# A change to a kernel

A Trainium2 kernel in Tile for eight cores. Each change is traced through the code before it is run; then its result is given, and at the end why.

## The inputs

From the reference program:

~~~python
D_MODEL = 1024
BATCH = 1
SEQ = 256
DEPTH = 2
CHUNK = 64
EPS = 1e-6
HG_HEADS = 4
HG_DK = 128
HG_DV = 128
HG_WIDTH = HG_HEADS * HG_DV
SW_HEADS = 8
KV_HEADS = 2
GROUP = SW_HEADS // KV_HEADS
HEAD_DIM = 64
SW_WIDTH = SW_HEADS * HEAD_DIM
KV_WIDTH = KV_HEADS * HEAD_DIM
WINDOW = 128
W_CHUNKS = WINDOW // CHUNK
IN_WIDTH = 4 * HG_WIDTH + SW_WIDTH + 2 * KV_WIDTH + 2 * D_MODEL
D_FF = 3584
N_EXPERTS = 8
TOP_K = 2
N_DENSE = (DEPTH + 1) // 2
N_MOE = DEPTH // 2
PLE_DIM = 256
kernel_name = "hybrid_hgrn2_swa_moe_trunk"
_drawn_inputs = setup_float32
def setup_float32(seed: int = 0) -> dict:
    key = jax.random.key(0)
    ks = jax.random.split(key, 24)
    f32 = jnp.float32
    def nrm(k, shape, fan_in):
        return jax.random.normal(k, shape, f32) * fan_in ** -0.5
    def gain(k, shape):
        return 1.0 + 0.02 * jax.random.normal(k, shape, f32)
    return {
        "x": jax.random.normal(ks[0], (BATCH, SEQ, D_MODEL), f32),
        "p": jax.random.normal(ks[1], (DEPTH, BATCH, SEQ, PLE_DIM), f32),
        "lb_logits": jax.random.normal(ks[2], (DEPTH, HG_WIDTH), f32),
        "g_mix": gain(ks[3], (DEPTH, D_MODEL)),
        "w_in": nrm(ks[4], (DEPTH, D_MODEL, IN_WIDTH), D_MODEL),
        "q_norm": gain(ks[5], (DEPTH, HEAD_DIM)),
        "k_norm": gain(ks[6], (DEPTH, HEAD_DIM)),
        "sinks": 0.5 * jax.random.normal(ks[7], (DEPTH, SW_HEADS), f32),
        "hgrn_norm": gain(ks[8], (DEPTH, HG_WIDTH)),
        "w_pa": nrm(ks[9], (DEPTH, HG_WIDTH, D_MODEL), HG_WIDTH),
        "w_pb": nrm(ks[10], (DEPTH, SW_WIDTH, D_MODEL), SW_WIDTH),
        "w_o": nrm(ks[11], (DEPTH, D_MODEL, D_MODEL), D_MODEL),
        "g_ffn": gain(ks[12], (DEPTH, D_MODEL)),
        "w_dense_gate": nrm(ks[13], (N_DENSE, D_MODEL, D_FF), D_MODEL),
        "w_dense_up": nrm(ks[14], (N_DENSE, D_MODEL, D_FF), D_MODEL),
        "w_dense_down": nrm(ks[15], (N_DENSE, D_FF, D_MODEL), D_FF),
        "w_router": nrm(ks[16], (N_MOE, D_MODEL, N_EXPERTS), D_MODEL),
        "w_moe_gate": nrm(ks[17], (N_MOE, N_EXPERTS, D_MODEL, D_FF), D_MODEL),
        "w_moe_up": nrm(ks[18], (N_MOE, N_EXPERTS, D_MODEL, D_FF), D_MODEL),
        "w_moe_down": nrm(ks[19], (N_MOE, N_EXPERTS, D_FF, D_MODEL), D_FF),
        "g_ple": gain(ks[20], (DEPTH, D_MODEL)),
        "w_ple_gate": nrm(ks[21], (DEPTH, D_MODEL, D_MODEL), D_MODEL),
        "w_ple_up": nrm(ks[22], (DEPTH, PLE_DIM, D_MODEL), PLE_DIM),
    }
def setup_float32(seed=0):
    import zlib
    import numpy as np
    out = dict(_drawn_inputs(seed))
    spreads = {}
    factors = {'q_norm': 6.389, 'k_norm': 3.697, 'sinks': 8.0, 'g_ple': 8.0}
    for name, (base, spread) in spreads.items():
        noise = np.random.default_rng([zlib.crc32(name.encode()), seed]).standard_normal(out[name].shape)
        drawn = base * np.exp(spread * noise) if base else spread * noise
        out[name] = __import__('jax').numpy.asarray(drawn.astype(out[name].dtype))
    for name, factor in factors.items():
        out[name] = (out[name] * factor).astype(out[name].dtype)
    return out
def setup_inputs():
    return {k: jnp.asarray(v).astype(jnp.bfloat16) for k, v in setup_float32(0).items()}
~~~

## The kernel

This version passes the check below. Parts that the changes do not touch are left out, as marked.

~~~python
import numpy as np
from concourse import mybir
import concourse.bass as bass
A = mybir.AluOpType
AF = mybir.ActivationFunctionType
AX = mybir.AxisListType
BF = mybir.dt.bfloat16
F16 = mybir.dt.float16
F32 = mybir.dt.float32
G8 = [list(range(8))]
ALL = ("core_a", "core_b", "hbm")
HEAD = ("core_a", "core_b")
EPS = 1e-6
CAP = 96
# ... lines 15 to 37 left out
def _consts():
    t = np.arange(128)
    c = np.zeros((128, 8, 128), np.float16)
    m = np.zeros((128, 8, 128), np.float16)
    for l in range(7):
        h = 64 >> l
        blk = t // (2 * h)
        mid = blk * 2 * h + h
        up = t >= mid
        for tt in range(128):
            if up[tt]:
                c[mid[tt]:tt + 1, l, tt] = 1
            else:
                c[tt + 1:mid[tt], l, tt] = 1
        m[:, l, :] = (blk[:, None] == blk[None, :]) & (~up)[:, None] & up[None, :]
    c[:, 7, :] = t[:, None] <= t[None, :]
    m[:, 7, :] = np.eye(128)
    m *= 0.5
    crev = (t[:, None] > t[None, :]).astype(np.float16)
    tri = (t[:, None] <= t[None, :]).astype(np.float16)
    return c.reshape(128, 1024), m.reshape(128, 1024), np.concatenate([crev, tri, np.ones((128, 128), np.float16), np.eye(128, dtype=np.float16)], 1)
def kernel(tc, ins, outs):
    nc = tc.nc
    V, S, P, T, Y = nc.vector, nc.scalar, nc.gpsimd, nc.tensor, nc.sync
# ... lines 62 to 66 left out
    with ExitStack() as es:
        cst = es.enter_context(tc.sbuf_pool(name="cst", bufs=1))
# ... lines 69 to 71 left out
        gat = es.enter_context(tc.sbuf_pool(name="gat", bufs=1))
        tmp = es.enter_context(tc.sbuf_pool(name="tmp", bufs=1))
        psp = es.enter_context(tc.psum_pool(name="psp", bufs=8))
        def ps(dt=F32):
            return psp.tile([128, 512 if dt == F32 else 1024], dt, tag="ps", name="ps")
        paced = []
        hold = [None]
        pending = []
        SYNC = mybir.DependencyInfo(mybir.DependencyClass.Sync, mybir.DependencyReason.DATA)
        def ins_of(i):
            return getattr(i, "ins", i)
        def load(out, in_):
            inst = ins_of(Y.dma_start(out=out, in_=in_))
            if hold[0] is not None:
                tc.add_manual_dep(inst, hold[0].name, SYNC, reason="gate")
            elif len(paced) >= DEPTH_Q:
# ... lines 88 to 113 stand in the diff
        idb = cst.tile([128, 128], BF, name="idb")
        V.tensor_copy(idb[:], id16)
        onesf = cst.tile([128, 128], F32, name="onesf")
        V.memset(onesf[:], 1.0)
        mhalf = cst.tile([128, 4], F32, name="mhalf")
        V.memset(mhalf[:], -0.5)
        halves = cst.tile([128, 2], F32, name="halves")
        V.memset(halves[:, 0:1], 0.0)
# ... lines 122 to 127 stand in the diff
        S.dma_start(out=lbr[:], in_=ins["lb_logits"][:, :].partition_broadcast(128))
        W = [dict(), dict()]
        def load_win(l, between=None):
            w = ins["w_in"][l].rearrange("(k p) f -> p k f", p=128)
            d = W[l]
            def sec(nm, width):
                c = chunk()
                d["_" + nm] = c[:, 0:8 * width].rearrange("p (k f) -> p k f", k=8)
                d[nm] = c[:].rearrange("p (k s f) -> p k s f", k=8, s=2) if width == 256 else d["_" + nm]
            def put(nm, a, b, reg, off):
                load(d["_" + nm][:, :, a:b], w[:, :, bass.ds(reg + off, b - a)])
            r = [lambda: (sec("fi", 256), put("fi", 0, 128, head * 128, 512)),
                 lambda: put("fi", 128, 256, head * 128, 1024),
                 lambda: (sec("sw", 192), put("sw", 0, 64, pid * 64, 2048)),
                 lambda: put("sw", 64, 128, kvh * 64, 2560),
                 lambda: put("sw", 128, 192, kvh * 64, 2688)]
            if between is not None:
                r.append(between)
            r += [lambda: (sec("qg", 256), put("qg", 0, 128, head * 128, 0)),
                  lambda: put("qg", 128, 256, head * 128, 1536),
                  lambda: (sec("gt", 256), put("gt", 0, 128, pid * 128, 2816)),
                  lambda: put("gt", 128, 256, pid * 128, 3840)]
            return r
        def load_small(l):
            d = W[l]
            d["pa"] = wsm.tile([128, 4, 128], BF, name=f"pa{l}")
            d["pb"] = wsm.tile([128, 8, 128], BF, name=f"pb{l}")
            d["wo"] = wsm.tile([128, 8, 128], BF, name=f"wo{l}")
            r = [lambda: load(d["pa"][:], ins["w_pa"][l].rearrange("(k p) f -> p k f", p=128))]
            for par in range(2):
                r.append(lambda par=par: load(d["pb"][par * 64:par * 64 + 64], ins["w_pb"][l].rearrange("(k p) f -> p k f", p=64)))
            r.append(lambda: load(d["wo"][:], ins["w_o"][l].rearrange("(k p) f -> p k f", p=128)))
            return r
        def load_ple(l):
            d = W[l]
            d["pg"] = wsm.tile([128, 8, 128], BF, name=f"pg{l}")
            d["pu"] = wsm.tile([128, 2, 128], BF, name=f"pu{l}")
            d["p"] = wsm.tile([128, 2, 256], BF, name=f"p{l}")
            return [lambda: load(d["p"][:], ins["p"][l, 0].rearrange("(t p) f -> p t f", p=128)),
                    lambda: load(d["pu"][:], ins["w_ple_up"][l].rearrange("(k p) f -> p k f", p=128)),
                    lambda: load(d["pg"][:], ins["w_ple_gate"][l].rearrange("(k p) f -> p k f", p=128))]
        cmat = cst.tile([128, 1024], F16, name="cmat")
        mask = cst.tile([128, 1024], F16, name="mask")
        qkg_b = cst.tile([128, 2, 2, 64], BF, name="qkg_b")
        snk_b = cst.tile([128, 2, 1], BF, name="snk_b")
        wr_b = cst.tile([128, 8], BF, name="wr_b")
        def load_consts():
            load(cmat[:], nc.inline_tensor(c_np, name="cmat_c")[:])
            load(qkg_b[:, :, 0, :], ins["q_norm"][:, :].partition_broadcast(128))
            load(qkg_b[:, :, 1, :], ins["k_norm"][:, :].partition_broadcast(128))
            load(snk_b[:], ins["sinks"][:, :].partition_broadcast(128))
            load(mask[:], nc.inline_tensor(m_np, name="mask_c")[:])
        for fn in load_win(0, load_consts):
            fn()
        load(wr_b[:], ins["w_router"][0])
        for fn in load_small(0):
            fn()
        fg = [chunk(), chunk()]
        fu = [chunk(), chunk()]
        for i in range(2):
            for nm, tl in (("w_dense_gate", fg), ("w_dense_up", fu)):
                src = ins[nm][0].rearrange("(k p) f -> p k f", p=128)
                load(tl[i][:, 0:1792].rearrange("p (k f) -> p k f", k=4), src[:, 4 * i:4 * i + 4, :])
        fd = [chunk(), chunk()]
# ... lines 192 to 199 stand in the diff
        dsrc = ins["w_moe_down"][0, 0].rearrange("(k p) f -> p k f", p=128)
        def moe_chunk(lst, src, kk):
            c = chunk()
            load(c[:].rearrange("p (k f) -> p k f", k=kk), src)
# ... lines 204 to 212 stand in the diff
        sgm = cst.tile([128, 8, 18], F32, name="sgm")
        cc = es.enter_context(tc.collective(replica_groups=G8, sems=NSEM, shared_outs=[t[:] for t in xb + sgs + [sgm, ob]]))
        free_sems = list(cc.sems)
        turn = [0]
        def next_buf():
            turn[0] += 1
            return xb[(turn[0] - 1) % 3][:].rearrange("p (r f) -> p r f", r=8)
        def send(out, in_, pat="R p f -> S p R f", a2a=False):
# ... lines 221 to 226 stand in the diff
        V.tensor_copy(gcol[:], gps[:, 0:24])
        gmix1 = cst.tile([128, 1], F32, name="gmix1")
        V.tensor_copy(gmix1[:], gcol[:, bass.ds(pid + 8, 1)])
        kab = cst.tile([128, 2, 2], F32, name="kab")
# ... lines 231 to 241 stand in the diff
            V.tensor_copy(qkg[:, l, 1, :], qkg_b[:, l, 1, :])
        snk = cst.tile([128, 2], F32, name="snk")
        V.tensor_copy(snk[:], snk_b[:, :, 0])
        wr = cst.tile([128, 8], F32, name="wr")
# ... lines 246 to 263 stand in the diff
            T.matmul(bp[:, 0:256], ones16, dg[:].rearrange("p t f -> p (t f)"), start=True, stop=True)
            return bp
        def to_rb(bp):
# ... lines 267 to 269 left out
        xsl = tmp.tile([128, 2, 128], BF, tag="xsl", name="xsl")
        hT = gat.tile([128, 8, 256], F16, tag="hT", name="hT")
        for k2 in range(2):
            pt = ps(BF)
            for k in range(4):
                for tt in range(2):
                    T.transpose(pt[:, k * 256 + tt * 128:k * 256 + tt * 128 + 128], xt[:, tt, (k2 * 4 + k) * 128:(k2 * 4 + k + 1) * 128], idb[:])
            for k in range(4):
                kk = k2 * 4 + k
                if k % 2:
                    S.activation(hT[:, kk, :], pt[:, k * 256:(k + 1) * 256], AF.Copy, scale=gcol[:, kk:kk + 1])
                else:
                    V.tensor_scalar(hT[:, kk, :], pt[:, k * 256:(k + 1) * 256], gcol[:, kk:kk + 1], None, A.mult)
        ms, rt = rstd_of(ssq[:], 1024, 2, "x")
        scl = (ms, rt, token_diag(rt))
        V.tensor_copy(xsl[:], xt[:, :, bass.ds(pid * 128, 128)])
        pt = ps(BF)
        for tt in range(2):
# ... lines 288 to 290 left out
        def ple_up(l):
            pt = ps(BF)
# ... lines 293 to 295 left out
            pT = tmp.tile([128, 512], BF, tag="pT", name="pT")
            V.tensor_copy(pT[:], pt[:, 0:512])
            pp = ps()
            for kk in range(2):
                if l == 0:
                    T.matmul(pp[:, 0:256], W[l]["pu"][:, kk, :], pT[:, kk * 256:(kk + 1) * 256], start=kk == 0, stop=kk == 1)
            if l == 1:
                for tt in range(2):
                    for kk in range(2):
                        T.matmul(pp[:, tt * 128:(tt + 1) * 128], pT[:, kk * 256 + tt * 128:kk * 256 + tt * 128 + 128], W[l]["pu"][:, kk, :], start=kk == 0, stop=kk == 1)
# ... lines 306 to 315 stand in the diff
            sp = ps()
            for tt in range(2):
                T.matmul(sp[:, tt * width:tt * width + 1], sq[:, tt * 128:(tt + 1) * 128], onesf[:, 0:1], start=True, stop=True)
# ... lines 319 to 325 stand in the diff
            done = V.tensor_scalar(pay[:], x_sl[:], gc, None, A.mult)
            hg = next_buf()
            sg = sgs.pop(0)
            if data_first:
                send(hg, pay[:])
            st = stats_payload(x_sl, 1, nm)
# ... lines 332 to 338 stand in the diff
            ms, rt = rstd_of(s2[:], 1024, 2, "x")
            return hg, (ms, rt, token_diag(rt))
        def mixer(l, hT, scl, nl):
            w = W[l]
            ms, rt, dg = scl
# ... lines 344 to 351 stand in the diff
            fiw = w["fi"].rearrange("p k s f -> p k (s f)")
            fps = ps()
            for k in range(8):
                T.matmul(fps[:, 0:256], hown[:, k, :], fiw[:, k, :], start=k == 0, stop=k == 7)
            for k in range(8):
                T.matmul(fps[:, 256:512], hT[:, k, 0:128], fiw[:, k, :], start=k == 0, stop=k == 7)
            fv = fps[:].rearrange("p (t s f) -> p t s f", t=2, s=2)
            lf = tmp.tile([128, 2, 128], F16, tag="lf", name="lf")
            iv = tmp.tile([128, 2, 128], F16, tag="iv", name="iv")
            if l == 0:
                for t in range(2):
                    S.activation(lf[:, t, :], fv[:, t, 0, :], AF.Softplus, scale=nrt[:, t:t + 1])
            else:
                zb = tmp.tile([128, 2, 128], F32, tag="zb", name="zb")
                l1 = tmp.tile([128, 2, 128], F32, tag="l1", name="l1")
                for t in range(2):
                    V.scalar_tensor_tensor(zb[:, t, :], fv[:, t, 0, :], nrt[:, t:t + 1], lnlb[:], A.mult, A.subtract)
                    S.activation(l1[:, t, :], fv[:, t, 0, :], AF.Softplus, scale=nrt[:, t:t + 1])
                for t in range(2):
                    S.activation(zb[:, t, :], zb[:, t, :], AF.Softplus)
                    V.tensor_tensor(lf[:, t, :], l1[:, t, :], zb[:, t, :], A.subtract)
            sps = ps()
            for tt in range(2):
                for k in range(8):
                    T.matmul(sps[:, tt * 192:tt * 192 + 192], hT[:, k, tt * 128:(tt + 1) * 128], w["sw"][:, k, :], start=k == 0, stop=k == 7)
            qk = sps[:, 0:384].rearrange("p (t c) -> p t c", t=2)[:, :, 0:128]
            sq2 = tmp.tile([128, 2, 128], F32, tag="sq2", name="sq2")
            S.activation(sq2[:], qk, AF.Square)
            qps = ps()
            for i, (src, s) in enumerate((("fi", 0), ("qg", 0), ("qg", 1))):
# ... lines 382 to 387 stand in the diff
            V.tensor_tensor(zq[:], qps[:, 0:384].rearrange("p (a f) -> p a f", a=3), rbo[:].unsqueeze(1).broadcast_to([128, 3, 128]), A.mult)
            th = tmp.tile([128, 3, 128], F32, tag="sg", name="sg", bufs=1)
            S.activation(th[:], zq[:], AF.Tanh, scale=0.5)
            D = tmp.tile([128, 8, 128], F16, tag="D", name="D", bufs=1)
            for b in range(2):
                ep = ps()
                T.matmul(ep[:], lf[:, 0, :], cmat[:, b * 512:(b + 1) * 512], start=True, stop=True)
                S.activation(D[:, b * 4:b * 4 + 4, :].rearrange("p a f -> p (a f)"), ep[:], AF.Exp, scale=-1.0)
# ... lines 396 to 402 stand in the diff
                P.tensor_tensor(rq[:, s, :], ev[:, s, :], mhalf[:, 0:2], A.pow)
            qn = tmp.tile([128, 2, 2, 64], F32, tag="qn", name="qn")
            for tt in range(2):
# ... lines 406 to 411 stand in the diff
                    T.transpose(tp[0:64, s * 256 + tt * 128:s * 256 + tt * 128 + 128], qn[:, s, tt, :], idf[:])
            kk = tmp.tile([128, 128], F16, tag="kk", name="kk")
            V.tensor_scalar(kk[:], th[:, 0, :], kab[:, l, 0:1], kab[:, l, 1:2], A.mult, A.add)
            q = tmp.tile([128, 128], F16, tag="q", name="q")
            V.scalar_tensor_tensor(q[:], th[:, 1, :], 1.0, zq[:, 1, :], A.add, A.mult)
            qkT = tmp.tile([64, 512], F32, tag="qkT", name="qkT", bufs=1)
            S.activation(qkT[:, 0:256], tp[0:64, 0:256], AF.Copy)
            S.activation(qkT[:, 256:512], tp[0:64, 256:512], AF.Copy)
            sc = ps()
# ... lines 421 to 425 left out
            op = ps()
            def levels(b):
                nk = 4 - b
                V.tensor_tensor(Dk[:, 4 * b:4 * b + nk, :], D[:, 4 * b:4 * b + nk, :], kk[:].unsqueeze(1).broadcast_to([128, nk, 128]), A.mult)
                V.tensor_tensor(Dq[:, 4 * b:4 * b + 4, :], D[:, 4 * b:4 * b + 4, :], q[:].unsqueeze(1).broadcast_to([128, 4, 128]), A.mult)
                sp = ps()
                for i in range(4):
                    lv = b * 4 + i
                    if lv < 7:
                        T.matmul(sp[:, i * 128:(i + 1) * 128], Dk[:, lv, :], Dq[:, lv, :], start=True, stop=True)
                    else:
                        T.matmul(sp[:, i * 128:(i + 1) * 128], kk[:], q[:], start=True, stop=True)
                return sp
            def masked(b, sp):
                V.tensor_tensor(Sm[:, b * 512:(b + 1) * 512], sp[:], mask[:, b * 512:(b + 1) * 512], A.mult)
                for i in range(4):
                    T.matmul(op[:, 0:128], Sm[:, (4 * b + i) * 128:(4 * b + i + 1) * 128], iv[:, 0, :], start=b + i == 0, stop=False)
            sp0 = levels(0)
            for n in range(4):
# ... lines 445 to 447 left out
                elif n == 2:
                    for i in range(2):
                        T.matmul(scv[0:64, 1, i * 64:i * 64 + 64], qkT[:, 128:192], qkT[:, 384 - i * 64:448 - i * 64], start=True, stop=True)
# ... lines 451 to 463 stand in the diff
            V.tensor_tensor(mx[:, 8:10], mx[:, 0:2], rq[:, 0, :], A.mult)
            V.tensor_scalar(mx[:, 2:4], mx[:, 8:10], snk[:, l:l + 1], -1.0, A.max, A.mult)
            pr = tmp.tile([128, 2, 128], F16, tag="pr", name="pr")
            for j in range(2):
# ... lines 468 to 474 stand in the diff
            S.activation(kd[:], rp[:, 0:128], AF.Exp, scale=-1.0)
            kp = tmp.tile([128, 128], F32, tag="kp", name="kp")
            S.activation(kp[:], lf[:, 1, :], AF.Exp, scale=-1.0)
            V.tensor_scalar(kp[:], kp[:], -0.5, 0.5, A.mult, A.add)
            kd2 = tmp.tile([128, 128], F16, tag="kd2", name="kd2")
            V.scalar_tensor_tensor(kd2[:], kd[:], flag[:, 0:1], kp[:], A.mult, A.mult)
            T.matmul(rp[:, 128:256], kd2[:], iv[:, 1, :], start=True, stop=True)
            st = tmp.tile([128, 128], F16, tag="st", name="st")
            V.tensor_copy(st[:], rp[:, 128:256])
            T.matmul(op[:, 0:128], Dq[:, 7, :], st[:], start=False, stop=True)
            V.tensor_tensor(mx[:, 4:6], mx[:, 4:6], mx[:, 6:8], A.add)
# ... lines 486 to 488 left out
            pps = ps(F16)
            for j in range(2):
# ... lines 491 to 497 stand in the diff
            S.activation(pT[:], pps[:, 0:256], AF.Copy)
            pay = act.tile([128, 256], F16, tag="pay", name=f"ypay{l}", bufs=4)
            sq = tmp.tile([128, 128], F32, tag="osq", name="osq")
            so = tmp.tile([128, 2], F32, tag="so", name="so")
# ... lines 502 to 510 stand in the diff
            for n in range(4):
                b = 64 * (n % 2)
                j = n // 2
                T.matmul(yp[b:b + 64, j * 64:j * 64 + 64], v3[:, (0, 0, 1, 2)[n], :], pT[:, j * 128 + b:j * 128 + b + 64], start=True, stop=True)
            V.tensor_copy(pay[:, 128:256], yp[:, 0:128])
            dgo = tmp.tile([128, 128], F16, tag="dgo", name="dgo")
            V.tensor_scalar(dgo[:], id16, ro[:, 0:1], None, A.mult)
            T.matmul(op[:, 128:256], o16[:], dgo[:], start=True, stop=True)
            done = V.scalar_tensor_tensor(pay[:, 0:128], op[:, 128:256], ghalf[:, l:l + 1], gs[:], A.mult, A.mult)
# ... lines 520 to 525 stand in the diff
            S.activation(gtf, gtf, AF.Tanh, scale=0.5)
            pap = ps()
            for h in range(4):
                T.matmul(pap[:, 0:256], w["pa"][:, h, :], yg[:, 2 * h:2 * h + 2, 0:128], start=h == 0, stop=h == 3)
            pbp = [ps(), ps()]
# ... lines 531 to 535 left out
            V.scalar_tensor_tensor(m1[:], gt[:, 0, :], 1.0, pap[:, 0:256], A.add, A.mult)
            m2 = tmp.tile([128, 256], F32, tag="m2", name="m2")
            for par in range(2):
                vw = lambda a: a.rearrange("p (j r q) -> p j r q", j=2, r=2)[:, :, par, :]
                V.scalar_tensor_tensor(vw(m2[:]), vw(gt[:, 1, :]), 1.0, pbp[par][:, 0:128].rearrange("p (j q) -> p j q", j=2), A.add, A.mult)
            mp = act.tile([128, 256], F16, tag="pay", name=f"mpay{l}", bufs=4)
            done = V.tensor_tensor(mp[:], m1[:], m2[:], A.add)
# ... lines 543 to 549 stand in the diff
            return wp
        def reduce_scatter(part, done, x_sl, nm, nload):
            rx = next_buf()
# ... lines 553 to 559 stand in the diff
            x2 = act.tile([128, 256], F32, tag="xr", name="x2" + nm, bufs=3)
            V.tensor_tensor(x2[:], x_sl[:], rp[:, 0:256], A.add)
            return x2, pu
        def ple(l, x_sl, pu, nload):
            hT, (_, _, dg) = norm_gather(x_sl, gcol[:, 18 + l:19 + l], f"ple{l}", nload)
            pp = ps()
            for k in range(8):
                T.matmul(pp[:, 0:256], W[l]["pg"][:, k, :], hT[:, k, :], start=k == 0, stop=k == 7)
            rb = to_rb(token_bcast(dg))
            th = tmp.tile([128, 256], F32, tag="th", name="th")
            V.tensor_tensor(th[:], pp[:, 0:256], rb[:], A.mult)
            S.activation(th[:], th[:], AF.Tanh, scale=0.5)
            S.activation(dummy[:], th[:, 0:1], AF.Softplus)
            V.scalar_tensor_tensor(th[:], th[:], 1.0, pu[:], A.add, A.mult)
            xn = act.tile([128, 256], F32, tag="xr", name=f"xn{l}", bufs=3)
            V.tensor_tensor(xn[:], x_sl[:], th[:], A.add)
            return xn
        def ple_out(l, x_sl, pu):
            hT, (_, rt, _) = norm_gather(x_sl, gcol[:, 18 + l:19 + l], f"ple{l}", 99)
            xp = ps()
            for tt in range(2):
                T.transpose(xp[:, tt * 128:(tt + 1) * 128], x_sl[:, tt * 128:(tt + 1) * 128], idf[:])
# ... lines 582 to 588 stand in the diff
                pp = ps()
                for k in range(8):
                    T.matmul(pp[:, 0:128], hT[:, k, tt * 128:(tt + 1) * 128], W[l]["pg"][:, k, :], start=k == 0, stop=k == 7)
                S.activation(th[:, tt, :], pp[:, 0:128], AF.Tanh, scale=rh[:, tt:tt + 1])
# ... lines 593 to 602 stand in the diff
            for s, tl in enumerate((fg, fu)):
                for k in range(8):
                    wv = tl[k // 4][:, 0:1792].rearrange("p (k f) -> p k f", k=4)
                    T.matmul(pgu[0:112, s * 256:(s + 1) * 256], wv[:, k % 4, m * 112:m * 112 + 112], hT[:, k, :], start=k == 0, stop=k == 7)
            if m == 0:
                rb = to_rb(token_bcast(dg))
            th = tmp.tile([128, 256], F32, tag="fth", name="fth")
            gu = tmp.tile([128, 2, 256], F32, tag=("D", "Dq")[m % 2], name="gu", bufs=1)
            V.tensor_tensor(gu[0:112], pgu[0:112, :].rearrange("p (s f) -> p s f", s=2), rb[0:112, :].unsqueeze(1).broadcast_to([112, 2, 256]), A.mult)
            S.activation(th[0:112, :], gu[0:112, 0, :], AF.Tanh, scale=0.5)
            z = tmp.tile([128, 256], F32, tag="fz", name="fz")
            P.tensor_tensor(z[0:112, :], gu[0:112, 0, :], gu[0:112, 1, :], A.mult)
            V.tensor_scalar(th[0:112, :], th[0:112, :], 0.5, 0.5, A.mult, A.add)
            V.tensor_tensor(av[0:112, m, :], th[0:112, :], z[0:112, :], A.mult)
        part = gat.tile([128, 8, 256], F16, tag="part", name="part")
        for d in range(0, 8, 2):
            dp = ps()
            for dd in range(2):
                for m in range(4):
                    wv = fd[m // 2][0:112, :].rearrange("p (k f) -> p k f", k=2)
                    T.matmul(dp[:, dd * 256:(dd + 1) * 256], wv[:, m % 2, (d + dd) * 128:(d + dd + 1) * 128], av[0:112, m, :], start=m == 0, stop=m == 3)
            if d % 4:
                done = V.tensor_copy(part[:, d:d + 2, :].rearrange("p a f -> p (a f)"), dp[:])
# ... lines 626 to 639 stand in the diff
        V.tensor_scalar(hx16[:], x1[:], gcol[:, 17:18], None, A.mult)
        pt = ps(F16)
        for tt in range(2):
            T.transpose(pt[:, tt * 128:(tt + 1) * 128], hx16[:, tt * 128:(tt + 1) * 128], id16)
        hpay = act.tile([128, 256], F16, tag="pay", name="hpay", bufs=4)
        done = V.tensor_copy(hpay[:], pt[:, 0:256])
        hxf = tmp.tile([128, 256], F32, tag="hxf", name="hxf")
        V.tensor_scalar(hxf[:], x1[:], gcol[:, 17:18], None, A.mult)
        st = stats_payload(x1, 9, "moe", hxf)
        htm = next_buf()
# ... lines 650 to 656 stand in the diff
        V.tensor_copy(sqt[:], L[:, :, 0])
        _, rt = rstd_of(sqt[:], 1024, 2, "x")
        m8 = act.tile([128, 2, 8], F32, name="m8")
        for tt in range(2):
# ... lines 661 to 663 left out
        iota = act.tile([128, CAP], F32, name="iota")
        P.iota(iota[:], pattern=[[1, CAP]], base=0, channel_multiplier=0, allow_small_or_imprecise_dtypes=True)
# ... lines 666 to 671 left out
        cp = ps()
# ... lines 673 to 675 left out
        V.tensor_tensor(pos[:], sel[:], cp[:, 0:2], A.mult)
        V.tensor_scalar(pos[:], pos[:], -1.0, None, A.add)
        dd = act.tile([128, 2], F32, name="dd")
# ... lines 679 to 685 stand in the diff
        V.tensor_scalar(gate[:], gate[:], -0.5, 0.5, A.mult, A.add)
        Pd = act.tile([128, 2, CAP], F16, name="Pd")
        Pg = act.tile([128, 2, CAP], F16, name="Pg")
        for tt in range(2):
            V.tensor_scalar(Pd[:, tt, :], iota[:], pos[:, tt:tt + 1], rt[:, tt:tt + 1], A.is_equal, A.mult)
        for tt in range(2):
            V.tensor_scalar(Pg[:, tt, :], iota[:], pos[:, tt:tt + 1], gate[:, tt:tt + 1], A.is_equal, A.mult)
        hs = act.tile([128, 8, CAP], F16, name="hs")
        for b in range(2):
            hp = ps()
            for k in range(4):
# ... lines 697 to 705 stand in the diff
        PgT = act.tile([CAP, 256], F16, name="PgT")
        V.tensor_copy(PgT[:], pgp[0:CAP, 0:256])
        ma = act.tile([128, 28, CAP], F16, name="ma")
        for j in range(14):
            pg_ = ps()
            pu_ = ps()
            for pt_, lst in ((pg_, mg), (pu_, mu)):
                wv = lst[j][:].rearrange("p (k f) -> p k f", k=8)
                for i in range(2):
                    for k in range(8):
                        T.matmul(pt_[:, i * CAP:(i + 1) * CAP], wv[:, k, i * 128:(i + 1) * 128], hs[:, k, :], start=k == 0, stop=k == 7)
            th = tmp.tile([128, 2 * CAP], F32, tag="mth", name="mth")
            S.activation(th[:], pg_[:, 0:2 * CAP], AF.Tanh, scale=0.5)
            z = tmp.tile([128, 2 * CAP], F32, tag="mz", name="mz")
            V.scalar_tensor_tensor(z[:], th[:], 1.0, pg_[:, 0:2 * CAP], A.add, A.mult)
            V.scalar_tensor_tensor(ma[:, 2 * j:2 * j + 2, :].rearrange("p a f -> p (a f)"), z[:], 0.5, pu_[:, 0:2 * CAP], A.mult, A.mult)
        yp = [ps(), ps()]
        for f in range(28):
            wv = md[f // 2][:].rearrange("p (k f) -> p k f", k=2)
            for hh in range(2):
                T.matmul(yp[hh][0:CAP, :], ma[:, f, :], wv[:, f % 2, hh * 512:(hh + 1) * 512], start=f == 0, stop=f == 27)
        ys_t = tmp.tile([128, 1024], F16, tag="Dq", name="ys", bufs=1)
        ys = ys_t[0:CAP, :]
        V.tensor_copy(ys[:, 0:512], yp[0][0:CAP, :])
        S.activation(ys[:, 512:1024], yp[1][0:CAP, :], AF.Copy)
        part = gat.tile([128, 8, 256], F16, tag="part", name="part")
        for d in range(0, 8, 2):
# ... lines 733 to 735 left out
            if d % 4:
                done = V.tensor_copy(part[:, d:d + 2, :].rearrange("p a f -> p (a f)"), dp[:])
            else:
                S.activation(part[:, d:d + 2, :].rearrange("p a f -> p (a f)"), dp[:], AF.Copy)
        x2, pu = reduce_scatter(part, done, x1, "1", 99)
# ... lines 741 to 743 left out
        for tt, eng in enumerate((Y, S)):
            eng.dma_start(out=outs[0][0, tt * 128:(tt + 1) * 128, :], in_=og[:, tt].rearrange("p r f -> p (r f)"))
~~~

## The check

Each version is built for the chip and then run in the instruction-level simulator with its race detector on. The run must end, and the outputs must be finite and agree with the reference within bounds. A version can fail by a data race, a semaphore race, a deadlock, NaN or inf, wrong values, a read of memory that it has not written, or a refusal by the build. The simulator fills memory that was never written with NaN and refuses most reads of bytes that still belong to an earlier tile. Tile gives a tile its slot at its first write; tiles of one tag take their slots in the order in which the code first writes them, while other ready work may be reordered; a deadlock over slots is found when the kernel is built. The race detector takes semaphore waits and drains, with what follows from them, as order. Queue order serves between TensorE's matmuls and transposes, except in the row-tile case below; on another engine it does not order a compute instruction's write after an earlier compute instruction's read, whatever the distance. It also counts as data races, when nothing orders them, two engines on one PSUM bank and 32-partition quadrant, reads included; two matmuls from different row tiles of one tiling mode into one bank and quadrant; and two Pool instructions in which different Q7 cores both read or both write the same 16 partitions, the cores being counted from each operand's start partition. A wait on an engine's compute instruction covers its earlier compute instructions. Most reads of SBUF or PSUM bytes last written under another tensor's name are refused, padding included.

## Change 1, to the kernel above

~~~diff
--- before.py
+++ after.py
@@ -88,26 +88,28 @@
                 tc.add_manual_dep(inst, paced[-DEPTH_Q].name, SYNC, reason="pace")
             paced.append(inst)
             return inst
-        def later(fn):
-            pending.append(fn)
-        def stream(gate, n):
+        def later(t, fn):
+            pending.append((t, fn))
+        def stream(gate, us):
             hold[0] = ins_of(gate)
-            for _ in range(min(n, len(pending))):
-                pending.pop(0)()
+            while pending and us > 0:
+                t, fn = pending.pop(0)
+                fn()
+                us -= t
         def chunk():
             return ring.tile([128, 2048], BF, tag="ring", name="ring")
-        xt = gat.tile([128, 2, 1024], BF, tag="part", name="xt")
+        xt = gat.tile([128, 2, 1024], BF, tag="xt", name="xt")
         Y.dma_start(out=xt[:, 0, :], in_=ins["x"][0, 0:128, :])
-        S.dma_start(out=xt[:, 1, :], in_=ins["x"][0, 128:256, :])
+        Y.dma_start(out=xt[:, 1, :], in_=ins["x"][0, 128:256, :])
+        c_np, m_np, misc_np = _consts()
+        misc = cst.tile([128, 512], F16, name="misc")
+        S.dma_start(out=misc[:], in_=nc.inline_tensor(misc_np, name="misc_c")[:])
         grow = cst.tile([24, 128], BF, name="grow")
         S.dma_start(out=grow[0:16, :], in_=ins["g_mix"][:, :].rearrange("l (k f) -> (l k) f", f=128))
         S.dma_start(out=grow[16:18, :], in_=ins["g_ffn"][:, :])
         S.dma_start(out=grow[18:20, :], in_=ins["g_ple"][:, :])
         S.dma_start(out=grow[20:22, :], in_=ins["hgrn_norm"][:, :])
         S.dma_start(out=grow[22:24, :], in_=ins["lb_logits"][:, :])
-        c_np, m_np, misc_np = _consts()
-        misc = cst.tile([128, 512], F16, name="misc")
-        S.dma_start(out=misc[:], in_=nc.inline_tensor(misc_np, name="misc_c")[:])
         crev, tri, ones16, id16 = (misc[:, i * 128:(i + 1) * 128] for i in range(4))
         idf = cst.tile([128, 128], F32, name="idf")
         V.tensor_copy(idf[:], id16)
@@ -122,6 +124,10 @@
         V.memset(halves[:, 1:2], 1.0)
         epsc = cst.tile([128, 1], F32, name="epsc")
         V.memset(epsc[:], EPS)
+        wz = cst.tile([128, 512], F16, name="wz")
+        V.memset(wz[:], 0.0)
+        dummy = cst.tile([128, 1], F32, name="dummy")
+        S.activation(dummy[:], epsc[:], AF.Softplus)
         flag = cst.tile([128, 1], F32, name="flag")
         V.tensor_copy(flag[:], halves[:, bass.ds(half, 1)])
         lbr = cst.tile([128, 2, 128], BF, name="lbr")
@@ -192,8 +198,10 @@
         for i in range(2):
             load(fd[i][0:112, :].rearrange("p (k f) -> p k f", k=2),
                  ins["w_dense_down"][0].rearrange("(k p) f -> p k f", p=112)[:, 2 * i:2 * i + 2, :])
-        for fn in load_ple(0) + load_win(1) + load_small(1) + load_ple(1):
-            later(fn)
+        small_t, ple_t = [0.8, 0.8, 0.8, 1.5], [0.4, 0.4, 1.5]
+        win_t = [1.5, 1.5, 0.8, 0.8, 0.8, 1.5, 1.5, 1.5, 1.5]
+        for t, fn in zip(ple_t + win_t + small_t + ple_t, load_ple(0) + load_win(1) + load_small(1) + load_ple(1)):
+            later(t, fn)
         mg, mu, md = [], [], []
         gsrc = ins["w_moe_gate"][0, 0].rearrange("(k p) f -> p k f", p=128)
         usrc = ins["w_moe_up"][0, 0].rearrange("(k p) f -> p k f", p=128)
@@ -204,9 +212,9 @@
             lst.append(c)
         for j in range(14):
             for lst, src in ((mg, gsrc), (mu, usrc)):
-                later(lambda lst=lst, src=src, j=j: moe_chunk(lst, src[:, :, j * 256:(j + 1) * 256], 8))
+                later(1.6, lambda lst=lst, src=src, j=j: moe_chunk(lst, src[:, :, j * 256:(j + 1) * 256], 8))
         for j in range(14):
-            later(lambda j=j: moe_chunk(md, dsrc[:, 2 * j:2 * j + 2, :], 2))
+            later(1.6, lambda j=j: moe_chunk(md, dsrc[:, 2 * j:2 * j + 2, :], 2))
         xb = [cst.tile([128, 2048], F16, name=f"xb{i}") for i in range(3)]
         ob = cst.tile([128, 2, 8, 128], BF, name="ob")
         sgs = [cst.tile([128, 8, 2], F32, name=f"sgs{i}") for i in range(4)]
@@ -221,6 +229,11 @@
             r = free_sems.pop(0)
             inc = cc.remote_dma_broadcast_einops(out, in_, remote_sem=r, **({"rearrange": pat} if a2a else {"repeat": pat}))
             cc.wait_inc(r, inc, acquire=[out])
+        def keep_warm(dep, n, mov=None):
+            wps = ps()
+            for i in range(n):
+                T.matmul(wps[:], dep, wz[:], start=True, stop=True)
+        keep_warm(wz[:, 0:128], 9)
         gps = ps(BF)
         T.transpose(gps[:, 0:24], grow[:, :], idb[0:24, 0:24])
         gcol = cst.tile([128, 24], F32, name="gcol")
@@ -231,11 +244,10 @@
         V.memset(kab[:, 0, 0:1], -0.5)
         V.memset(kab[:, 0, 1:2], 0.5)
         ghalf = cst.tile([128, 2], F32, name="ghalf")
-        V.tensor_scalar(ghalf[:], gcol[:, 20:22], 0.5, None, A.mult)
+        V.tensor_scalar(ghalf[:], gcol[:, 20:22], 0.5 * 128 ** 0.5, None, A.mult)
         lnlb = cst.tile([128, 128], F32, name="lnlb")
         V.tensor_tensor(lnlb[:], lbr[:, 0, :], lbr[:, 1, :], A.subtract)
         S.activation(lnlb[:], lnlb[:], AF.Softplus)
-        dummy = cst.tile([128, 1], F32, name="dummy")
         qkg = cst.tile([128, 2, 2, 64], F32, name="qkg")
         for l in range(2):
             V.tensor_scalar(qkg[:, l, 0, :], qkg_b[:, l, 0, :], 0.125, None, A.mult)
@@ -246,18 +258,17 @@
         V.tensor_copy(wr[:], wr_b[:])
         ssq = act.tile([128, 2], F32, name="ssq0")
         sqj = gat.tile([128, 1024], F16, tag="hown", name="sqj")
-        for tt in range(2):
-            S.activation(sqj[:], xt[:, tt, :], AF.Square, accum_out=ssq[:, tt:tt + 1])
+        V.scalar_tensor_tensor(sqj[:], xt[:, 0, :], 1.0, xt[:, 0, :], A.mult, A.mult, accum_out=ssq[:, 0:1])
+        sqk = gat.tile([128, 1024], F16, tag="part", name="sqk")
+        S.activation(sqk[:], xt[:, 1, :], AF.Square, accum_out=ssq[:, 1:2])
         def rstd_of(ssq_ap, n, width, nm):
-            r = act.tile([128, 4], F32, tag="rs" + nm, name="rs" + nm)
-            P.tensor_scalar(r[:, 0:width], ssq_ap, 1.0 / n, EPS, A.mult, A.add)
             r2 = act.tile([128, 4], F32, tag="rt" + nm, name="rt" + nm)
-            P.tensor_tensor(r2[:, 0:width], r[:, 0:width], mhalf[:, 0:width], A.pow)
-            return r, r2
+            P.scalar_tensor_tensor(r2[:, 0:width], ssq_ap, n * EPS, mhalf[:, 0:width], A.add, A.pow)
+            return ssq_ap, r2
         def token_diag(rt):
             dg = tmp.tile([128, 2, 128], F16, tag="dg", name="dg")
             for tt in range(2):
-                V.tensor_scalar(dg[:, tt, :], id16, rt[:, tt:tt + 1], None, A.mult)
+                V.tensor_scalar(dg[:, tt, :], id16, rt[:, tt:tt + 1], 32.0, A.mult, A.mult)
             return dg
         def token_bcast(dg):
             bp = ps()
@@ -306,10 +317,7 @@
             pu = act.tile([128, 256], F32, tag="pu", name=f"pu{l}")
             V.tensor_scalar(pu[:], pp[:, 0:256], 0.5, None, A.mult)
             return pu
-        def keep_warm(dep, n):
-            wps = ps()
-            for i in range(n):
-                T.matmul(wps[:], dep, cmat[:, 0:512], start=True, stop=True)
+        st_done = [None]
         def stats_payload(x_sl, width, nm, hxf=None):
             sq = tmp.tile([128, 256], F32, tag="sq", name="sq")
             S.activation(sq[:], x_sl[:], AF.Square)
@@ -319,7 +327,7 @@
                 if width > 1:
                     T.matmul(sp[:, tt * width + 1:tt * width + 9], hxf[:, tt * 128:(tt + 1) * 128], wr[:], start=True, stop=True)
             st = act.tile([128, 2 * width], F32, name="st" + nm)
-            V.tensor_copy(st[:], sp[:, 0:2 * width])
+            st_done[0] = V.tensor_copy(st[:], sp[:, 0:2 * width])
             return st
         def norm_gather(x_sl, gc, nm, nload, nwarm=8, data_first=False):
             pay = act.tile([128, 256], F16, tag="pay", name="pay" + nm, bufs=4)
@@ -332,7 +340,7 @@
             send(sg[:], st[:])
             if not data_first:
                 send(hg, pay[:])
-            stream(done, nload)
+            stream(st_done[0], nload)
             keep_warm(pay[:, 0:128], nwarm)
             s2 = act.tile([128, 2], F32, name="s2" + nm)
             V.tensor_reduce(s2[:], sg[:].rearrange("p r c -> p c r"), AX.X, A.add)
@@ -344,8 +352,8 @@
             nrt = tmp.tile([128, 3], F32, tag="nrt", name="nrt")
             rown = nrt[:, 2:3]
             V.tensor_copy(rown, rt[:, bass.ds(half, 1)])
-            V.tensor_scalar(nrt[:, 0:1], rown, -1.0, None, A.mult)
-            V.tensor_scalar(nrt[:, 1:2], rt[:, 0:1], -1.0, None, A.mult)
+            V.tensor_scalar(nrt[:, 0:1], rown, -32.0, None, A.mult)
+            V.tensor_scalar(nrt[:, 1:2], rt[:, 0:1], -32.0, None, A.mult)
             hown = gat.tile([128, 8, 128], F16, tag="hown", name="hown")
             V.tensor_copy(hown[:, 0:4, :], hT[:, 0:4, bass.ds(half * 128, 128)])
             V.tensor_copy(hown[:, 4:8, :], hT[:, 4:8, bass.ds(half * 128, 128)])
@@ -382,6 +390,8 @@
                 for k in range(8):
                     T.matmul(qps[:, i * 128:(i + 1) * 128], w[src][:, k, s, :], hown[:, k, :], start=k == 0, stop=k == 7)
             bp = token_bcast(dg)
+            gp = ps()
+            gate_mm = lambda sl: [T.matmul(gp[:, s * 256:(s + 1) * 256], w["gt"][:, k, s, :], hT[:, k, :], start=k == 0, stop=k == 7) for s in sl for k in range(8)]
             rbo = tmp.tile([128, 128], F32, tag="rbo", name="rbo")
             V.tensor_copy(rbo[:], bp[:, bass.ds(half * 128, 128)])
             zq = tmp.tile([128, 3, 128], F32, tag="zq", name="zq")
@@ -396,7 +406,7 @@
             ss = tmp.tile([128, 2, 2], F32, tag="ss", name="ss")
             V.tensor_reduce(ss[:].rearrange("p s t -> p t s"), sq2[:].rearrange("p t (s d) -> p t s d", s=2), AX.X, A.add)
             ev = tmp.tile([128, 2, 2], F32, tag="ev", name="ev")
-            V.tensor_scalar(ev[:], ms[:, 0:2].unsqueeze(1).broadcast_to([128, 2, 2]), EPS, None, A.mult)
+            V.tensor_scalar(ev[:], ms[:, 0:2].unsqueeze(1).broadcast_to([128, 2, 2]), 1024 * EPS, EPS / 1024, A.add, A.mult)
             V.scalar_tensor_tensor(ev[:], ss[:], 1.0 / 64, ev[:], A.mult, A.add)
             rq = tmp.tile([128, 2, 2], F32, tag="rq", name="rq")
             for s in (1, 0):
@@ -406,6 +416,7 @@
                 V.tensor_tensor(qn[:, 0, tt, :], qk[:, tt, 0:64], qkg[:, l, 0, :], A.mult)
             for tt in range(2):
                 V.scalar_tensor_tensor(qn[:, 1, tt, :], qk[:, tt, 64:128], rq[:, 1, tt:tt + 1], qkg[:, l, 1, :], A.mult, A.mult)
+            gate_mm([0])
             tp = ps()
             for s in range(2):
                 for tt in range(2):
@@ -451,13 +462,9 @@
                 else:
                     ws = 64 * (n - 1)
                     T.matmul(scv[64:128, n // 2, :], qkT[:, n * 64:n * 64 + 64], qkT[:, 256 + ws:256 + ws + 128], start=True, stop=True)
-            V.tensor_scalar(iv[:, 0, :], fv[:, 0, 1, :], rown, None, A.mult)
+            V.tensor_scalar(iv[:, 0, :], fv[:, 0, 1, :], rown, 32.0, A.mult, A.mult)
             sp1 = levels(1)
             masked(0, sp0)
-            gp = ps()
-            for s in range(2):
-                for k in range(8):
-                    T.matmul(gp[:, s * 256:(s + 1) * 256], w["gt"][:, k, s, :], hT[:, k, :], start=k == 0, stop=k == 7)
             rb = to_rb(bp)
             mx = tmp.tile([128, 10], F32, tag="mx", name="mx")
             V.tensor_reduce(mx[:, 0:2], scv, AX.X, A.max)
@@ -468,7 +475,7 @@
                 S.activation(pr[:, j, :], scv[:, j, :], AF.Exp, bias=mx[:, 2 + j:3 + j], scale=rq[:, 0, j:j + 1], accum_out=mx[:, 4 + j:5 + j])
             S.activation(mx[:, 6:8], mx[:, 2:4], AF.Exp, bias=snk[:, l:l + 1])
             masked(1, sp1)
-            V.tensor_scalar(iv[:, 1, :], fv[:, 1, 1, :], rt[:, 0:1], None, A.mult)
+            V.tensor_scalar(iv[:, 1, :], fv[:, 1, 1, :], rt[:, 0:1], 32.0, A.mult, A.mult)
             rp = ps()
             T.matmul(rp[:, 0:128], crev, lf[:, 1, :], start=True, stop=True)
             kd = tmp.tile([128, 128], F32, tag="kd", name="kd")
@@ -491,7 +498,7 @@
                 T.transpose(pps[:, j * 128:(j + 1) * 128], pr[:, j, :], id16)
             v3 = tmp.tile([128, 3, 64], F16, tag="v3", name="v3")
             for t in range(2):
-                V.tensor_scalar(v3[:, 2 * t, :], sps[:, t * 192 + 128:t * 192 + 192], rt[:, t:t + 1], None, A.mult)
+                V.tensor_scalar(v3[:, 2 * t, :], sps[:, t * 192 + 128:t * 192 + 192], rt[:, t:t + 1], 32.0, A.mult, A.mult)
             V.tensor_copy(v3[0:64, 1, :], v3[0:64, 2, :])
             V.tensor_copy(v3[64:128, 1, :], v3[64:128, 0, :])
             pT = tmp.tile([128, 256], F16, tag="prT", name="prT")
@@ -502,9 +509,8 @@
             S.activation(sq[:], op[:, 0:128], AF.Square, accum_out=so[:, 0:1])
             o16 = tmp.tile([128, 128], F16, tag="o16", name="o16")
             V.tensor_copy(o16[:], op[:, 0:128])
-            P.tensor_scalar(so[:, 1:2], so[:, 0:1], 1.0 / 128, EPS, A.mult, A.add)
             ro = tmp.tile([128, 1], F32, tag="ro", name="ro")
-            P.tensor_tensor(ro[:], so[:, 1:2], mhalf[:, 0:1], A.pow)
+            P.scalar_tensor_tensor(ro[:], so[:, 0:1], 128 * EPS, mhalf[:, 0:1], A.add, A.pow)
             gs = tmp.tile([128, 128], F32, tag="gs", name="gs")
             V.scalar_tensor_tensor(gs[:], th[:, 2, :], 1.0, zq[:, 2, :], A.add, A.mult)
             yp = ps()
@@ -520,6 +526,7 @@
             yg = next_buf()
             send(yg, pay[:])
             stream(done, nl[0])
+            gate_mm([1])
             gt = tmp.tile([128, 2, 256], F32, tag="gt", name="gt", bufs=1)
             V.tensor_tensor(gt[:], gp[:].rearrange("p (s f) -> p s f", s=2), rb[:].unsqueeze(1).broadcast_to([128, 2, 256]), A.mult)
             gtf = gt[:].rearrange("p s f -> p (s f)")
@@ -543,7 +550,7 @@
             m_g = next_buf()
             send(m_g, mp[:])
             stream(done, nl[1])
-            keep_warm(mp[:, 0:128], 10)
+            keep_warm(mp[:, 0:128], 4)
             wp = ps()
             for k in range(8):
                 T.matmul(wp[:, 0:256], w["wo"][:, k, :], m_g[:, k, :], start=k == 0, stop=k == 7)
@@ -553,7 +560,7 @@
             send(rx, part[:], "R p S f -> S p R f", a2a=True)
             stream(done, nload)
             pu = ple_up(int(nm))
-            keep_warm(part[:, 0, 0:128], 8)
+            keep_warm(part[:, 0, 0:128], 4)
             rp = ps()
             for r in range(8):
                 T.matmul(rp[:, 0:256], id16, rx[:, r, :], start=r == 0, stop=r == 7)
@@ -582,7 +589,7 @@
             xT = tmp.tile([128, 2, 128], F32, tag="xT", name="xT")
             V.tensor_copy(xT[:].rearrange("p t f -> p (t f)"), xp[:, 0:256])
             rh = tmp.tile([128, 2], F32, tag="rh", name="rh")
-            V.tensor_scalar(rh[:], rt[:, 0:2], 0.5, None, A.mult)
+            V.tensor_scalar(rh[:], rt[:, 0:2], 16.0, None, A.mult)
             opay = act.tile([128, 2, 128], BF, name="opay")
             th = tmp.tile([128, 2, 128], F32, tag="th", name="th")
             for tt in range(2):
@@ -593,10 +600,10 @@
                 V.scalar_tensor_tensor(th[:, tt, :], th[:, tt, :], 1.0, pu[:, tt * 128:(tt + 1) * 128], A.add, A.mult)
                 V.tensor_tensor(opay[:, tt, :], xT[:, tt, :], th[:, tt, :], A.add)
             return opay
-        wp = mixer(0, hT, scl, (2, 2))
+        wp = mixer(0, hT, scl, (3, 3.5))
         x1 = act.tile([128, 256], F32, tag="xr", name="x1_0", bufs=3)
         V.scalar_tensor_tensor(x1[:], wp[:, 0:256], 0.5, xs[:], A.mult, A.add)
-        hT, (_, _, dg) = norm_gather(x1, gcol[:, 16:17], "ffn0", 9, data_first=True)
+        hT, (_, _, dg) = norm_gather(x1, gcol[:, 16:17], "ffn0", 12, nwarm=4, data_first=True)
         av = tmp.tile([128, 4, 256], F16, tag="Sm", name="av", bufs=1)
         for m in range(4):
             pgu = ps()
@@ -626,14 +633,15 @@
             else:
                 S.activation(part[:, d:d + 2, :].rearrange("p a f -> p (a f)"), dp[:], AF.Copy)
         lbt = cst.tile([128, 1], F32, name="lbt")
-        V.tensor_tensor(lbt[:], gcol[:, 22:23], gcol[:, 23:24], A.subtract)
+        tc.add_manual_dep(ins_of(V.tensor_tensor(lbt[:], gcol[:, 22:23], gcol[:, 23:24], A.subtract)), ins_of(done).name,
+                          mybir.DependencyInfo(mybir.DependencyClass.NoSync, mybir.DependencyReason.DATA), reason="order")
         S.activation(lbt[:], lbt[:], AF.Tanh, scale=0.5)
         V.tensor_scalar(kab[:, 1, 0:1], lbt[:], -0.25, -0.25, A.mult, A.add)
         V.tensor_scalar(kab[:, 1, 1:2], lbt[:], 0.25, 0.25, A.mult, A.add)
         x2, pu = reduce_scatter(part, done, x1, "0", 3)
-        xn = ple(0, x2, pu, 3)
-        hT, scl = norm_gather(xn, gmix1[:, 0:1], "mix1", 8)
-        wp = mixer(1, hT, scl, (3, 2))
+        xn = ple(0, x2, pu, 5)
+        hT, scl = norm_gather(xn, gmix1[:, 0:1], "mix1", 15, nwarm=12)
+        wp = mixer(1, hT, scl, (3.5, 3))
         x1 = act.tile([128, 256], F32, tag="xr", name="x1_1", bufs=3)
         V.scalar_tensor_tensor(x1[:], wp[:, 0:256], 0.5, xn[:], A.mult, A.add)
         hx16 = tmp.tile([128, 256], F16, tag="hx16", name="hx16")
@@ -650,7 +658,8 @@
         send(htm, hpay[:])
         sg = sgm
         send(sg[:], st[:])
-        stream(done, 99)
+        stream(st_done[0], 999)
+        keep_warm(hpay[:, 0:128], 5)
         L = act.tile([128, 2, 9], F32, name="L")
         V.tensor_reduce(L[:].rearrange("p t c -> p (t c)"), sg[:].rearrange("p r c -> p c r"), AX.X, A.add)
         sqt = act.tile([128, 2], F32, name="sqt")
@@ -679,7 +688,7 @@
         V.tensor_tensor(dd[:], m8[:, :, 1], m8[:, :, 0], A.subtract)
         V.tensor_tensor(dd[:], dd[:], rt[:, 0:2], A.mult)
         w2 = act.tile([128, 2], F32, name="w2")
-        S.activation(w2[:], dd[:], AF.Tanh, scale=0.5)
+        S.activation(w2[:], dd[:], AF.Tanh, scale=16.0)
         V.tensor_scalar(is1[:], is1[:], 2.0, -1.0, A.mult, A.add)
         gate = act.tile([128, 2], F32, name="gate")
         V.tensor_tensor(gate[:], is1[:], w2[:], A.mult)
@@ -697,9 +706,9 @@
                 for tt in range(2):
                     T.matmul(hp[:, k * CAP:(k + 1) * CAP], htm[:, b * 4 + k, tt * 128:(tt + 1) * 128], Pd[:, tt, :], start=tt == 0, stop=tt == 1)
             if b:
-                S.activation(hs[:, b * 4:b * 4 + 4, :].rearrange("p k c -> p (k c)"), hp[:, 0:4 * CAP], AF.Copy)
+                S.activation(hs[:, b * 4:b * 4 + 4, :].rearrange("p k c -> p (k c)"), hp[:, 0:4 * CAP], AF.Copy, scale=32.0)
             else:
-                V.tensor_copy(hs[:, b * 4:b * 4 + 4, :].rearrange("p k c -> p (k c)"), hp[:, 0:4 * CAP])
+                V.tensor_scalar(hs[:, b * 4:b * 4 + 4, :].rearrange("p k c -> p (k c)"), hp[:, 0:4 * CAP], 32.0, None, A.mult)
         pgp = ps(F16)
         for tt in range(2):
             T.transpose(pgp[0:CAP, tt * 128:(tt + 1) * 128], Pg[:, tt, :], id16)
~~~

### Trace

**Step 1. Hunks in order.**
- `later`/`stream`: entries carry a time; the budget is in time.
- `xt` goes from gat tag "part" to its own tag; its second DMA moves to Y; `misc` is loaded earlier.
- New `wz` [128,512] F16. `dummy` moves up, with an early Softplus.
- Load lists carry times; 42 MoE entries at 1.6.
- `keep_warm` is defined earlier and streams `wz`; one call of 9 is added.
- `ghalf` gains `128 ** 0.5`; the sum of squares is split over V and S, with new `sqk` on tag "part".
- `rstd_of` becomes one Pool instruction and returns `ssq_ap`; factors of 32 appear in `token_diag`, `nrt`, `iv`, `v3`, `rh`, `w2`, `hs`; `ev` changes.
- `st_done` gates loads. Gate matmuls split into `gate_mm([0])` and `gate_mm([1])`; `gp` is first written earlier.
- `ro` is one Pool instruction. Warm counts and budgets change. `lbt` gets a NoSync edge.

**Step 2. Load lists.** `zip` needs equal lengths, or weights vanish. Times: 3+9+4+3 = 19. Functions: `load_ple` 3, `load_win(1)` with `between` None 5+4 = 9, `load_small` 1+2+1 = 4, `load_ple` 3, so 19.

Running the budgets:
- Mixer 0, 3: 2.6, 2.2, 0.7, -0.8, so four entries, all of ple0 and the first "fi". Then 3.5: 2.0, 1.2, 0.4, -0.4, so "fi" second half and all of "sw".
- ffn0, 12: four at 1.5 leave 6, three at 0.8 leave 3.6, then 2.1, 1.7, 1.3, -0.2, so eleven. All 19 are out.
- Reduce 0, 3: 2 chunks. ple 5: 4. mix1 15: 10. Mixer 1, 3.5 and 3: 3 and 2. That is 21 MoE chunks; 999 takes the other 21.

`W[0]["p"]` is loaded before `ple_up(0)`, and all of `win1` before mixer 1, so no reader precedes its load.

**Step 3. Can the larger early MoE loads deadlock on ring slots?** First writes in code order: 10 initial chunks (4 win0, 6 dense), 4 win1, then MoE. By the end of mixer 1, 35 chunks have been issued rather than 27. A chunk load without a slot waits for an older chunk's last reader. Those readers are matmuls of mixer 0, the dense block, mixer 1 or the MoE loop, and each needs only chunks loaded earlier. What stands behind a stalled load on Y is later loads and the output store. No printed edge leads back. The ring's count is in lines left out.

**Step 4. The gate `st_done`.** Is it set before use? `st = stats_payload(...)` precedes `stream(st_done[0], nload)` in `norm_gather`, and the MoE section calls `stats_payload(x1, 9, "moe", hxf)` before its stream. The instruction is a VectorE copy, which precedes the loads in code. It is closed.

**Step 5. The factor 32.** The new `r2 = (ssq + n*EPS)^-0.5` is the old value over sqrt(1024) = 32. Each printed consumer:
- `token_diag`: times 32.
- `nrt[:,0:1]` and `nrt[:,1:2]`: -32. `rown` is raw, and `iv[:,0]` multiplies by 32; `iv[:,1]` too.
- `v3`: both slices times 32; slice 1 is copied from them.
- `rh`: 0.5 becomes 16.
- MoE: `Pd` carries raw `rt`, and both `hs` branches multiply by 32. `w2` uses scale 16 on `dd * rt`.
- `ms` was mean + EPS; `ev` was that times EPS. The new one is (ssq + 1024·EPS)·EPS/1024, which is equal.

Does `Pd` in F16 lose precision? Values near 0.03 are normal numbers; the matmul sums in fp32 before the 32. Lines 661 to 663 are not printed; `rt` could enter there unseen.

**Step 6. The head norm.** `ro` is now 1/sqrt(128) of the old one, and `ghalf` holds `0.5 * 128 ** 0.5`. The product at `done = V.scalar_tensor_tensor(pay[:, 0:128], op[:, 128:256], ghalf...` is unchanged. `dgo` in F16 shrinks by 11.3, still far above the F16 subnormals for ordinary row norms.

**Step 7. Legality of the Pool instructions.** Operands of `P.scalar_tensor_tensor` are `ssq_ap`, `mhalf`, `r2`: all SBUF (`ssq`, `s2`, `sqt`, `so`), all fp32. The Trainium skill's PSUM page forbids Pool a PSUM operand; none is one. All start at partition 0, so Q7 cores match. Pow on Pool stands already in `rq`. Whether the builder takes this form on Pool the Trainium skill does not say.

The V square with `accum_out` accumulates into fp32 `ssq[:, 0:1]`; the S one writes column 1. Separate junk tiles `sqj` and `sqk` are used, so the engines share no output.

**Step 8. Tags.** `sqk` takes the "part" slot, and `part` later takes it after `sqk` is released; every byte of `part` is written by the copies before its reads. `xt` no longer shares that slot. Growth is 4 KiB for `xt` and 1 KiB for `wz`; the total cannot be formed, as the ring size and pools are left out.

**Step 9. `keep_warm`.** `wz` is wholly set by `V.memset(wz[:], 0.0)` before the first call. Both operands are F16 in every call (`pay`, `mp`, `part`, `hpay`, `wz`). `wps` has one bank and no reader. `dummy` reads `epsc`, set just above.

**Step 10. PSUM slots with the earlier `gp`.** First writes run fps, sps, qps, bp, ep, ep, gp, tp, sc, sp0, sp1, op. Before sp1, qps is freed by `zq`, the ep tiles by Exp, tp by the `qkT` copies. Live at op: fps, sps, bp, gp, sc, sp0, sp1, op = 8 of 8. Does anything then need a ninth first? rp does, and sp0 frees at the `Sm` multiply, bp at `to_rb`, sc after the exps; none needs rp. The count fits exactly without a cycle.

**Step 11. The split gate group.** `gate_mm([0])` closes columns 0 to 255 with k = 7; `gate_mm([1])` starts at 256. The skill's PSUM page says a starting matmul clears bits over the bank, not data, and nothing accumulates to the first half afterwards. `gt` reads `gp` after both.

**Step 12. `hT` is now read after `send(yg)`.** In mixer 1 `hT` is an `xb` buffer, written by remote cores. With three in rotation, hg is a, yg is b, m_g is c, and the next send, `htm`, reuses a. A peer sends `htm` only after receiving this core's `mp`. `mp` needs `m1`, which needs `gt`, which needs `gp` from `gate_mm([1])`. So the late read ends before any peer may overwrite a. In mixer 0 `hT` is a local tile.

**Step 13. The `lbt` edge.** Arguments follow the order used in `load`. `done` is the VectorE copy at d = 6, the same engine; NoSync removes no real wait, since `lbt` reads only `gcol`. `kab[:, 1]` is read in mixer 1, later.

**Step 14. Weighing.** No printed line gives a certain fault. The riskiest new access is the second gate half reading `hT` after the exchange has begun; the chain `gp`, `gt`, `m1`, `mp` closes it. What remains is space growth of about 5 KiB against an unseen total, and builder acceptance of the Pool form. The forecast is a pass.

Verdict before the run: it passes the check (chance of passing: 80 in 100).

### Result

The version was refused by the build.

~~~text
ValueError: I-285: Engine Pool is invalid for TensorScalarPtr instruction. Must be DVE. A scalar_tensor_tensor runs only on the Vector engine (DVE), and the compiler refuses the program. Use nc.vector.scalar_tensor_tensor
~~~

## Trying a fix

The message says that engine Pool is invalid for a `TensorScalarPtr` instruction, which a `scalar_tensor_tensor` becomes and which only the Vector engine may run. Step 7 left that form's acceptance open. The change wrote it twice: in `rstd_of`, `P.scalar_tensor_tensor(r2[:, 0:width], ssq_ap, n * EPS, mhalf[:, 0:width], A.add, A.pow)`, and for `ro` with `128 * EPS`. Each replaced a Pool `tensor_scalar` and a Pool `tensor_tensor` with `A.pow`. No other printed Pool call has the form. A repair has to supply (ssq + n * EPS) to the power -0.5 in accepted forms. The two Pool forms of the passing version do so. A move to Vector would also need pow there, which no printed line shows. The new scaling and the returned `ssq_ap` stay.

~~~diff
--- before.py
+++ after.py
@@ -264,5 +264,6 @@
         def rstd_of(ssq_ap, n, width, nm):
             r2 = act.tile([128, 4], F32, tag="rt" + nm, name="rt" + nm)
-            P.scalar_tensor_tensor(r2[:, 0:width], ssq_ap, n * EPS, mhalf[:, 0:width], A.add, A.pow)
+            P.tensor_scalar(r2[:, 0:width], ssq_ap, 1.0, n * EPS, A.mult, A.add)
+            P.tensor_tensor(r2[:, 0:width], r2[:, 0:width], mhalf[:, 0:width], A.pow)
             return ssq_ap, r2
         def token_diag(rt):
@@ -511,5 +512,6 @@
             V.tensor_copy(o16[:], op[:, 0:128])
             ro = tmp.tile([128, 1], F32, tag="ro", name="ro")
-            P.scalar_tensor_tensor(ro[:], so[:, 0:1], 128 * EPS, mhalf[:, 0:1], A.add, A.pow)
+            P.tensor_scalar(so[:, 1:2], so[:, 0:1], 1.0, 128 * EPS, A.mult, A.add)
+            P.tensor_tensor(ro[:], so[:, 1:2], mhalf[:, 0:1], A.pow)
             gs = tmp.tile([128, 128], F32, tag="gs", name="gs")
             V.scalar_tensor_tensor(gs[:], th[:, 2, :], 1.0, zq[:, 2, :], A.add, A.mult)
~~~

Both refused instructions become pairs whose forms the passing version already used on Pool. The values match what the factors of 32 and `128 ** 0.5` expect. `r2` is rewritten in place on the same partitions, and `so` still has its second column, so no tile is added. The build stopped early, so the space growth of `xt` and `wz`, the ring and the eight PSUM slots remain untested. A pass is likelier than a second fault. Chance of passing: 80 in 100.

The patched version passed the check.

The run confirms that the two Pool pairs pass the build and the check together; neither was tested alone, and the patched version was not run on a chip. The patch cures the fault. It gives up the single Pool instruction in `rstd_of` and for `ro`, while the new scaling, `ssq_ap` and the dropped "rs" tile stay. The epsilon could instead be added on the Vector engine, leaving Pool the power.

## Why change 1 failed

The deciding rule comes from the build's own message: a `scalar_tensor_tensor` belongs to the Vector engine, wherever its operands lie. Before the change the norms were safe because each operation stood on Pool in a form of its own: `P.tensor_scalar` for the scale and the epsilon, then `P.tensor_tensor` for the power. The message does not say which of the two fused lines it met; either breaks the rule.

On a chip. The build refuses this version, so no program exists and nothing reaches a chip.

The trace in hindsight. Step 7 went wrong. It checked memory space, dtype and start partitions, left open whether the builder takes the form on Pool, and let it pass. Step 14 named the doubt again, said that no printed line gives a certain fault, which is false of the two fused lines, and forecast a pass. Evidence was in the code: in the printed lines before the change, every `scalar_tensor_tensor` is issued on `V`, while the calls on `P` are only `tensor_scalar`, `tensor_tensor` and `iota`. The `A.pow` already in `rq`, which the step cites, stands in a `tensor_tensor` and so supports the power on Pool, not the fused form.

Step 10's count at `op` is one too high, on the safe side: the first matmul into `op` reads `Sm`, and the multiply that writes `Sm` is the only reader of `sp0`, so `sp0` need not be counted beside `op`. The patched version keeps the same `gp` placement and passes, so no deadlock lay there. It also keeps `xt` on its own tag and the new `wz`, so the space growth that steps 8 and 14 left open fits. The factor-of-32 arithmetic of step 5 agrees with the code.

To carry over. When a change fuses two Pool instructions into one `scalar_tensor_tensor`, check that the instruction exists on that engine, not only that its operands are in SBUF: the build takes this form on the Vector engine alone.
